# A change to a kernel

A Trainium2 kernel in Tile. Each change is traced through the code before it is run; then its result is given, and at the end why.

## The inputs

From the reference program:

~~~python
D_MODEL = 1024
BATCH = 1
SEQ = 512
DEPTH = 2
SSM_GROUP = 16
N_GROUPS = D_MODEL // SSM_GROUP
SSM_STATE = 64
N_HEADS = 16
HEAD_DIM = D_MODEL // N_HEADS
ATTN_DIM = N_HEADS * HEAD_DIM
D_FF = 4 * D_MODEL
Q_BLOCK = 128
N_A_LAYERS = DEPTH // 2
N_B_LAYERS = DEPTH - N_A_LAYERS
RMS_EPS = 1e-6
DT_MIN = 1e-3
DT_MAX = 1e-1
DEPTH_2 = 1
MEM_LEN = 256
DIFF_HEADS = 8
DIFF_HEAD_DIM = 64
DIFF_V_DIM = 2 * DIFF_HEAD_DIM
DIFF_QK_WIDTH = DIFF_HEADS * 2 * DIFF_HEAD_DIM
DIFF_WIDTH = DIFF_HEADS * DIFF_V_DIM
CONV_WIDTH = D_MODEL
CONV_K = 3
MEM_HEADS = 4
MEM_HEAD_DIM = 256
MEM_WIDTH = MEM_HEADS * MEM_HEAD_DIM
N_BRANCH = 3
D_FF_2 = 4 * D_MODEL
NORM_EPS = 1e-6
MASK_VALUE = -1e30
SPLIT_SIZES = (DIFF_QK_WIDTH, DIFF_QK_WIDTH, DIFF_WIDTH, 3 * CONV_WIDTH, MEM_WIDTH, N_BRANCH * D_MODEL)
SPLIT_POINTS = tuple(int(v) for v in np.cumsum(SPLIT_SIZES)[:-1])
PROJ_WIDTH = int(sum(SPLIT_SIZES))
_drawn_inputs = setup_inputs
def setup_inputs(seed=0):
    out = dict(first_inputs(seed))
    for name, value in second_inputs(seed + 1).items():
        if name != "x":
            out[name + "_2"] = value
    return out
def setup_inputs(seed=0):
    import zlib
    import numpy as np
    out = dict(_drawn_inputs(seed))
    spreads = {}
    factors = {'ssm_a_re': 64.0,
     'norm_mem_g_2': 8.0,
     'q_norm_g_2': 6.577,
     'k_norm_g_2': 6.163,
     'lam_k1_2': 2.997,
     'lam_q2_2': 24.141,
     'lam_k2_2': 64.0,
     'subln_g_2': 11.855,
     'mq_norm_g_2': 8.0,
     'mk_norm_g_2': 8.0,
     'norm_mlp_g_2': 3.802}
    for name, (base, spread) in spreads.items():
        noise = np.random.default_rng([zlib.crc32(name.encode()), seed]).standard_normal(out[name].shape)
        drawn = base * np.exp(spread * noise) if base else spread * noise
        out[name] = __import__('jax').numpy.asarray(drawn.astype(out[name].dtype))
    for name, factor in factors.items():
        out[name] = (out[name] * factor).astype(out[name].dtype)
    return out
~~~

## The kernel

This version passes the check below. Parts that the changes do not touch are left out, as marked.

~~~python
import math
from contextlib import ExitStack
import numpy as np
import concourse.bass as bass
import concourse.tile as tile
from concourse import mybir
F32 = mybir.dt.float32
F32R = mybir.dt.float32r
I32 = mybir.dt.int32
AF = mybir.ActivationFunctionType
ALU = mybir.AluOpType
AX = mybir.AxisListType
P = 128
S = 512
D = 1024
M = 256
EPS = 1e-6
NEG = -1e30
MAGIC = 12582912.0
LAM_INIT = 0.8 - 0.6 * math.exp(-0.3 * 0)
AHEAD = 2
UBUFS = 10
SQ = (0, 1, 2, 3)
WH = (3, 5, 7)
WO = (4, 6, 8)
NT = (1, 2, 3, 5, 7)
# ... lines 27 to 33 stand in the diff
DF = (1,)
WL = (1, 1)
FILL = (9, 0, 2, 0, 1, 1, 0, 0, 2, 3, 0, 1, 1, 0, 1, 1, 0, 0, 0, 0, 2, 0, 1, 1, 0, 0, 0, 0, 0, 1, 0, 0, 2, 0, 1, 1, 0, 0, 1, 0, 0, 0, 0, 0, 6, 0, 2, 2, 0, 2, 6, 5, 1, 3)
MULT, ADD, SUB, MAX, MIN = ALU.mult, ALU.add, ALU.subtract, ALU.max, ALU.min
C_MSK, C_SH, C_SF, C_LT, C_HM, C_END = 0, 128, 176, 224, 230, 246
GAINS = ("mlp0", "mlp1", "kv", "mix1", "fin", "mix2", "mlp2", "mem")
G_OFF = {n: 8 * i for i, n in enumerate(GAINS)}
O_QN, O_KN, O_SUB, O_MQ, O_MK, O_BG, O_CW, O_BF, O_END = 64, 65, 66, 67, 69, 71, 95, 119, 120
def const_pack():
    c = np.zeros((P, C_END), np.float32)
    r = np.arange(P)
# ... lines 45 to 66 left out
def layout(**a):
# ... lines 68 to 74 left out
    o["xT"] = c(x.T.reshape(8, P, S).transpose(1, 0, 2))
    o["xU"] = c(x.reshape(64, 8, 64, 16)[:, ::-1].transpose(1, 3, 2, 0).reshape(P, 64, 64))
    o["memT"] = c(f("mem_2")[0].T.reshape(8, P, M).transpose(1, 0, 2))
    def pair(v):
        return v.reshape((32, 2, 64) + v.shape[2:]).transpose(
            (1, 2, 0) + tuple(range(3, 1 + v.ndim))).reshape((P, 32) + v.shape[2:])
    pa = np.empty((P, 3, 32), np.float32)
    pa[:, 0] = pair(np.broadcast_to(f("ssm_log_dt")[0][:, None], (64, 64)))
    pa[:, 1] = pair(f("ssm_a_re")[0])
    pa[:, 2] = pair(f("ssm_a_im")[0])
    o["spA"] = pa
    o["spB"] = np.stack([pair(f("ssm_b_re")[0]), pair(f("ssm_b_im")[0])], axis=1)
    o["spC"] = np.stack([pair(f("ssm_c_re")[0].transpose(0, 2, 1)),
                         pair(f("ssm_c_im")[0].transpose(0, 2, 1))], axis=1)
# ... lines 89 to 96 left out
    for n, v in zip(GAINS, (f("mlp_norm")[0], f("mlp_norm")[1], f("kv_norm"), f("mix_norm")[1], f("final_norm"),
# ... lines 98 to 111 left out
    def stat(w):
        kk, n = w.shape
        return c(w.reshape(kk // D, 8, P, n // P, P).transpose(3, 0, 2, 1, 4))
    def mov(w):
        return c(w.reshape(4, 2, P, 2, S).transpose(3, 0, 2, 1, 4))
    wg = f("ssm_w_glu")[0].reshape(4, 8, 2, 16, 2 * D).transpose(0, 2, 1, 3, 4).reshape(D, 2 * D)
    o["glu"] = stat(wg)
    for l in range(2):
        o[f"w1_{l}"] = stat(f("mlp_w1")[l])
        o[f"w2_{l}"] = stat(f("mlp_w2")[l])
# ... lines 122 to 125 left out
    o["wv"] = mov(kvf[:, D:2 * D])
# ... lines 127 to 140 left out
class Ctx:
    def __init__(self, nc, tc, a):
        self.nc, self.tc, self.a = nc, tc, a
        self.es, self.pe_ = ExitStack(), ExitStack()
        self.cp = self.pool(self.es, "cp", 1)
        self.wp = self.pool(self.es, "wp", 2)
        self.sm = self.pool(self.es, "sm", 2)
        self.zp = self.pool(self.es, "zp", 16)
        self.pm = self.pool(self.es, "pm", 2, space=bass.MemoryType.PSUM)
        self.tp = self.pa = None
        self.due = []
        self.rest = nc.vector
        self.n = 0
    def pool(self, es, n, b, **k):
        return es.enter_context(self.tc.tile_pool(name=n, bufs=b, **k))
    def close(self):
        self.pe_.close()
        self.es.close()
    def nm(self, s):
        self.n += 1
        return f"{s}_{self.n}"
    def t(self, s="t", dt=F32):
        return self.tp.tile([P, S], dt, tag="t", name=self.nm(s), bufs=58 - UBUFS)
    def u(self, s="u", dt=F32):
        return self.tp.tile([P, S], dt, tag="u", name=self.nm(s), bufs=UBUFS)
    def x(self, s, dt=F32R):
        return self.zp.tile([P, S], dt, tag="z", name=self.nm(s))
    def ps(self, s="ps"):
        return self.pa.tile([P, S], F32, tag="at", name=self.nm(s))
    def psum(self, bufs, banks=0):
        self.pe_.close()
        self.pa = self.pool(self.pe_, "pa", bufs, space=bass.MemoryType.PSUM, reuse_waits="tile")
        if banks:
            t = [self.pa.tile([P, S], F32, tag=f"bank{i}", name=self.nm("bank"), bufs=1) for i in range(5)]
            self.bank = [(t[2 * i], t[2 * i + 1], t[4][:, 256 * i:256 * i + 256]) for i in range(2)]
    def acc(self, s="acc"):
        return self.pm.tile([P, S], F32, tag="acc", name=self.nm(s))
    def macc(self, s="macc"):
        return self.pq.tile([P, S], F32, tag="mem", name=self.nm(s))
# ... lines 180 to 190 left out
    def load_more(self):
        nc = self.nc
        nc.sync.dma_start(self.cst, self.a["cst"])
        nc.scalar.copy(self.ident_r, self.ident)
        nc.scalar.copy(self.mask_r, self.cst[:, C_MSK:C_MSK + 128])
        nc.scalar.copy(self.sel, self.cst[:, C_SH:C_LT])
    def gain(self, n):
        return self.pc[:, G_OFF[n]:G_OFF[n] + 8]
# ... lines 199 to 211 left out
    def rsqrt(self, out, ms, pool, shape):
        y = pool.tile(shape, F32, name=self.nm("rq_y"), tag=f"rq_y{shape[1]}")
        p = pool.tile(shape, F32, name=self.nm("rq_p"), tag=f"rq_p{shape[1]}")
        self.newton(out, ms, y, p)
    def exp(self, out, x, pool, shape):
        v = self.nc.vector
        w = shape[1]
        mk = lambda n, dt=F32: pool.tile(shape, dt, name=self.nm(n), tag=f"{n}{w}")
        k, r, acc, xc, sc = mk("ek"), mk("er"), mk("ea"), mk("ex"), mk("es", I32)
        v.tensor_scalar(xc, x, -87.0, 88.0, MAX, MIN)
# ... lines 222 to 227 left out
            v.scalar_tensor_tensor(acc, acc, 1.0 / f, r, ADD, MULT)
        v.tensor_scalar(sc, k, 127.0, 8388608.0, ADD, MULT)
        v.scalar_tensor_tensor(out, acc, 1.0, sc.bitcast(F32), ADD, MULT)
    def hilo(self, src, hi, lo):
        self.nc.scalar.copy(hi, src)
        self.nc.vector.tensor_tensor(lo, src, hi.bitcast(F32), SUB)
    def raw(self, ap):
        w = self.wp.tile([P, 8, 128], F32, tag="wraw", name=self.nm("wraw"), bufs=4)
        self.nc.sync.dma_start(w.rearrange("p a b -> p (a b)"), ap.rearrange("p a b -> p (a b)"))
        return w
    def plan(self):
# ... lines 239 to 245 stand in the diff
        v("wv", 0, "kv")
        o.append(("wf", (0, 0), "kv"))
        v("wv", 1, "kv")
        for m in range(8):
            o.append(("wk", (m, 0), "kv"))
            o.append(("wq", (m, 0), "mix1"))
        o.extend(("wo", (m, 0), None) for m in range(8))
        mlp(1)
        v("wvd", 0, None)
        v("wvd", 1, None)
        win = lambda m: o.append(("win", (m, 0), None))
# ... lines 257 to 261 left out
        o.extend(("wao", (m, 0), None) for m in range(8))
        for n in range(24):
            win((24, 40, 32)[n % 3] + n // 3)
        for br, w in ((2, "wmo"), (1, "wco")):
            for m in range(8):
                win(56 + 8 * br + m)
                o.append((w, (m, 0), None))
        o.extend(("woo", (m, 0), None) for m in range(8))
        mlp(2)
        self.order, self.used, self.now, self.ready, self.steps, self.at = o, 0, 0, {}, [], []
        t = 0
# ... lines 273 to 285 stand in the diff
        if gain is not None:
            sh = list(ap.shape)
            o = sh[1] * idx[1]
            f = w.rearrange("p a b -> p (a b)").rearrange("p (a b) -> p a b", a=sh[1])
            g = self.gain(gain)[:, o:o + sh[1]] if sh[1] < 8 else self.gain(gain)
            self.nc.gpsimd.tensor_tensor(f, f, g.unsqueeze(2).to_broadcast(sh), MULT)
        self.ready[i] = self.wide(w, self.rest)
    def wide(self, w, e):
        hi = self.hp.tile([P, 8, 128], F32R, tag="whi", name=self.nm("whi"), bufs=AHEAD + 2)
        lo = self.hp.tile([P, 8, 128], F32R, tag="wlo", name=self.nm("wlo"), bufs=AHEAD + 2)
        self.nc.scalar.copy(hi, w)
        e.tensor_tensor(lo, w, hi.bitcast(F32), SUB)
        return hi, lo
    def narrow(self, w, e):
        hi, lo = (self.t(n, F32R).rearrange("p (a b) -> p a b", b=128) for n in ("nhi", "nlo"))
        self.nc.scalar.copy(hi, w)
        e.tensor_tensor(lo, w, hi.bitcast(F32), SUB)
        return hi, lo
    def combine(self, i, name, idx):
# ... lines 305 to 316 stand in the diff
            g_.tensor_tensor(q(B[0], 1), q(B[0], 0), q(B[0], 1), ADD)
        def s2():
            r["s1"] = self.narrow(q(B[0], 1), g_)
# ... lines 320 to 326 stand in the diff
        def s6():
            r["s3"], r["s2"] = cut(self.wide(B[0], v))
        def s7():
            r["s4"] = self.narrow(q(A[0], 1), v)
        return s0, s1, s2, s3, s4, s5, s6, s7
    def supply(self, t):
        self.now = max(self.now, t)
        while self.steps and self.steps[-1][0] <= self.now:
            self.steps.pop()[2]()
    def weights(self, key):
        assert self.order[self.used] == key, (self.order[self.used], key)
        self.supply(self.at[self.used])
        self.used += 1
        return self.ready.pop(self.used - 1) if key[2] != PAIR else self.ready[self.used - 1]
    def later(self, n, fn):
        self.due.append([n, fn])
    def tick(self):
        now = []
        for d in self.due:
            d[0] -= 1
            if d[0] <= 0:
                now.append(d)
        self.due = [d for d in self.due if d[0] > 0]
        for d in now:
            d[1]()
    def flush(self):
        while self.due:
            self.tick()
    def group(self, name, idx, xs, fold=None, p=None):
        p, run = self.begin(name, idx, xs, fold, p)
        run(0, 8 * len(idx))
        return p
    def begin(self, name, idx, xs, fold=None, p=None):
        pe = self.nc.tensor
        self.tick()
        p = self.acc() if p is None else p
        last = 8 * len(idx) - 1
        w = {}
        def run(k0, k1):
            for i in range(k0, k1):
                if i // 8 not in w:
                    w[i // 8] = self.weights((name, idx[i // 8], fold))
                hi, lo = w[i // 8]
                k = i % 8
                if k and k % 2 == 0:
                    self.supply(self.now + 1)
                xh, xl = xs[0][i], xs[1][i]
                pe.matmul(p, hi[:, k], xh, start=i == 0, stop=False)
                pe.matmul(p, hi[:, k], xl, start=False, stop=False)
                pe.matmul(p, lo[:, k], xh, start=False, stop=i == last)
        return p, run
    def tokens(self, name, xs, half, fold=None, each=None):
        pe = self.nc.tensor
        acc = [self.ps("acv") for _ in range(4)]
        for kp in range(4):
            self.tick()
            hi, lo = self.weights((name, (half, kp), fold))
            wv = [w.rearrange("p a b -> p (a b)") for w in (hi, lo)]
            for kk in range(2):
                k = 2 * kp + kk
                wh, wl = (w[:, 512 * kk:512 * kk + 512] for w in wv)
                for t in range(4):
                    tk = slice(128 * t, 128 * t + 128)
                    xh, xl = xs[0][k][:, tk], xs[1][k][:, tk]
                    pe.matmul(acc[t], xh, wh, start=k == 0, stop=False)
                    pe.matmul(acc[t], xh, wl, start=False, stop=False)
                    pe.matmul(acc[t], xl, wh, start=False, stop=k == 7)
            if each is not None:
                each(kp)
        return acc
    def split(self, h, g=None, sums=()):
        v, s_ = self.nc.vector, self.nc.scalar
        hi, lo = [], []
        acc = [self.u("ssum") for _ in sums]
        sq = [self.u("sq") for _ in range(4)] if sums else None
        for m in range(8):
            a, b = self.x("xh"), self.x("xl")
            if g is None:
                self.hilo(h[m], a, b)
# ... lines 406 to 408 left out
            hi.append(a)
            lo.append(b)
            for i, (f, e) in enumerate(sums):
                q = sq[(len(sums) * m + i) % 4] if m else acc[i]
                s_.activation(q, h[m], AF.Square, scale=1.0 if f is None else f[:, m:m + 1])
                if m:
                    e.tensor_tensor(acc[i], acc[i], q, ADD)
        return (hi, lo), acc
    def halves(self, x, e):
        hi, lo = self.t("sh", F32R), self.t("sl", F32R)
        self.nc.scalar.copy(hi, x)
        e.tensor_tensor(lo, x, hi.bitcast(F32), SUB)
        return hi, lo
    def colsum(self, acc):
        p = self.ps("csum")
        for t in range(4):
            for i, x in enumerate(acc):
# ... lines 426 to 428 left out
    def allsum(self, acc):
        p = self.ps("rbp")
        for i, x in enumerate(acc):
            self.nc.tensor.matmul(p, self.ones_r, x, start=i == 0, stop=i == 1)
        return p
    def small(self, n, w=4):
        return self.sm.tile([P, w], F32, tag=f"{n}{w}", name=self.nm(n))
    def diag(self, col):
        v = self.nc.vector
        dg, r = [], self.sm.tile([P, 2, 4], F32R, name=self.nm("dgc"), tag="dgc")
# ... lines 439 to 445 left out
    def bcast(self, dg, name="rb"):
        p = self.allsum(dg)
        rb = self.t(name)
        self.nc.scalar.copy(rb, p)
# ... lines 450 to 455 left out
    def glu(self, x, zs):
        v, s_ = self.nc.vector, self.nc.scalar
        for m in range(8):
            early = self.ps if m < 2 else self.acc
            pg = self.group("glu", [(8 + m, 0)], zs, p=early())
            th = self.t("th")
            s_.activation(th, pg, AF.Tanh, scale=0.5)
            pv = self.group("glu", [(m, 0)], zs, p=early())
# ... lines 464 to 466 left out
    def mlp(self, h, n, out=None):
        v, s_, g_, pe = self.nc.vector, self.nc.scalar, self.nc.gpsimd, self.nc.tensor
        xs, (sq,) = self.split(h, self.gain(f"mlp{n}"), ((None, EM and g_ or v),))
        R = {}
        L, H = slice(0, 256), slice(256, 512)
        def n0():
            R["q"] = self.halves(sq, g_)
        def n1():
            R["d"] = self.diag(self.rcol(self.colsum(R["q"])))
        def n2():
            R["b"] = self.bcast(R["d"])
            while pend:
                hidden(*pend.pop(0))
# ... lines 480 to 571 stand in the diff
        out = [Y[:, 0:128], Z, Y[:, 128:512], X]
        for qb in (1, 3, 0, 2):
            L = 128 * (qb + 1)
            for i, (l, r) in enumerate(pairs):
                pe.matmul(out[qb], l[:, 128 * qb:128 * qb + 128], r[:, 0:L], start=i == 0, stop=False,
                          skip_group_check=True)
            pe.matmul(out[qb][:, L - 128:L], self.ident_r, self.mask_r, start=False, stop=True,
                      skip_group_check=True)
        return out
    def softmax(self, sc, scale=None):
        v, s_ = self.nc.vector, self.nc.scalar
        X, Y, Z = (self.t(n) for n in ("px", "py", "pz"))
        o = [Y[:, 0:128], Z[:, 0:256], Y[:, 128:512], X]
        nm, su, rs = self.small("nm"), self.small("su"), self.small("rs")
        nm2 = nm if scale is None else self.small("nm2")
        for qs in ((1,), (3, 0, 2)) if scale is not None else ((1,), (3,), (0,), (2,)):
            for qb in qs:
                v.tensor_reduce(nm[:, qb:qb + 1], sc[qb], AX.X, MAX, negate=True)
            if scale is not None:
                c = slice(1, 2) if len(qs) == 1 else slice(0, 4)
                v.tensor_tensor(nm2[:, c], nm[:, c], scale[:, c], MULT)
            for qb in qs:
                c = slice(qb, qb + 1)
# ... lines 595 to 598 left out
    def transposed(self, pr, s, z=None):
        pe = self.nc.tensor
        X, Y, Z = self.bank[s]
        Z = Z if z is None else z
        o = [X, Y[:, 0:384], Z, Y[:, 384:512]]
# ... lines 604 to 607 left out
        hl = []
        for p, w in ((X, 512), (Y, 512), (Z, 256)):
            a, b = (self.t(n, F32R)[:, :w] for n in ("ph", "pl"))
            self.hilo(p, a, b)
            hl.append((a, b))
        return [hl[0], tuple(x[:, 0:384] for x in hl[1]), hl[2], tuple(x[:, 384:512] for x in hl[1])]
    def pv(self, o, pt, vh, vl):
        pe = self.nc.tensor
        for kb in range(4):
            ah, al = pt[kb]
            d = o[:, 128 * kb:512]
            pe.matmul(d, vh[kb], ah, start=kb == 0, stop=False, skip_group_check=True)
            pe.matmul(d, vh[kb], al, start=False, stop=False, skip_group_check=True)
            pe.matmul(d, vl[kb], ah, start=False, stop=kb == 3, skip_group_check=True)
    def normed(self, h, rb, g=None):
        v, xs = self.nc.vector, ([], [])
        def each(kp):
            for m in (2 * kp, 2 * kp + 1):
                n = self.u("xn")
# ... lines 627 to 632 left out
                self.hilo(n, x, y)
                xs[0].append(x)
                xs[1].append(y)
        return xs, each
    def token_parts(self, acc, rc):
        v, s_ = self.nc.vector, self.nc.scalar
# ... lines 639 to 646 left out
    def head_parts(self, acc, rc):
        v, s_ = self.nc.vector, self.nc.scalar
        out = []
        for t in range(4):
            out.append([])
            for i in range(2):
                w = self.t("vhl", F32R)
                hi, lo = (w.rearrange("p (h x d) -> p h x d", x=2, d=64)[:, :, x] for x in range(2))
                src = acc[t][:, 256 * i:256 * i + 256].rearrange("p (h d) -> p h d", d=64)
                s_.activation(hi, src, AF.Copy, scale=rc[:, t:t + 1])
                v.scalar_tensor_tensor(lo, src, rc[:, t:t + 1], hi.bitcast(F32), MULT, SUB)
                out[t].append(w)
        return out
    def pv2(self, o, pt, vs):
        pe = self.nc.tensor
        for kb in range(4):
            ah, al = pt[kb]
            c = slice(128 * kb, 512)
            pe.matmul(o[:, c], vs[kb], ah, start=kb == 0, stop=False, skip_group_check=True)
            pe.matmul(o[0:64, c], vs[kb][:, 0:64], al, start=False, stop=kb == 3, skip_group_check=True)
    def fox(self, h):
        nc, v, s_, g_, pe = self.nc, self.nc.vector, self.nc.scalar, self.nc.gpsimd, self.nc.tensor
        a = self.a
        xs, (sq,) = self.split(h, None, ((None, v),))
        c = self.cst
        lt = lambda i: c[:, C_LT + i:C_LT + i + 1]
        N = {}
        hd = self.dp.tile([8, P, S], F32, name="hd")
        def n0():
            N["q"] = self.halves(sq, v)
# ... lines 677 to 683 left out
        for i, f in zip(NF, (n0, n1, n2)):
            self.later(i, f)
        acc = self.tokens("wv", xs, 0, "kv")
        rc = N["c"]
        vs = [self.head_parts(acc, rc)]
        p = self.group("wf", [(0, 0)], xs, "kv")
        rb = N["b"]
        xn, each = self.normed(h, lambda: rb)
# ... lines 692 to 695 left out
        s_.activation(f1, f1, AF.Exp, scale=-1.0)
        s_.activation(f1, f1, AF.Ln, bias=self.ones[:, 0:1])
        v.scalar_tensor_tensor(f1, f0, 0.0, f1, MIN, SUB)
        v.tensor_tensor_scan(f0, self.ones[:, 0:1].to_broadcast([P, S]), f1, 0.0, MULT, ADD)
        fh = self.t("fh", F32R)
        s_.copy(fh, f0)
        v.tensor_tensor(f1, f0, fh.bitcast(F32), SUB)
        L, R = self.t("L"), self.t("R")
        v.tensor_scalar(L, fh.bitcast(F32), lt(0), lt(2), MULT, ADD)
        v.scalar_tensor_tensor(L, f1, lt(1), L, MULT, ADD)
        v.tensor_scalar(R, fh.bitcast(F32), lt(3), lt(5), MULT, ADD)
        v.scalar_tensor_tensor(R, f1, lt(4), R, MULT, ADD)
        ha, hb = slice(0, 64), slice(64, 128)
        qb_, kb_ = [], []
        for i in range(2):
            qa, qb = self.t("qa", F32R), self.t("qb", F32R)
            s_.copy(qa[hb], L[hb])
            s_.copy(qb[ha], L[ha])
            qb_.append((qa, qb))
            kb_.append((self.t("ka", F32R), self.t("kb", F32R)))
        vs.append(self.head_parts(self.tokens("wv", xs, 1, "kv", each), rc))
# ... lines 717 to 746 left out
        oh, ol, part = [], [], []
# ... lines 748 to 762 left out
        more = fillers()
# ... lines 764 to 773 left out
        self.rest = WL[0]and g_ or v
        with self.tc.manual_schedule(engines={mybir.EngineType.PE}):
            sf = head(0)
            for n in range(16):
# ... lines 778 to 789 left out
                pv, lo = self.ps("pv"), self.t("olo")
# ... lines 791 to 794 left out
                if i:
                    a1, b1 = self.t("oh", F32R), self.t("ol", F32R)
# ... lines 797 to 809 left out
        self.rest = v
# ... lines 811 to 813 left out
    def square_parts(self, z, fast=False):
        g_ = self.nc.gpsimd
        q, hi, lo = self.t("sq"), self.t("qh", F32R), self.t("ql", F32R)
# ... lines 817 to 823 left out
    def rms(self, qs, half, width, put, back=True, when=WH):
# ... lines 825 to 827 left out
        R = {}
# ... lines 829 to 865 left out
    def ssm(self, es):
        nc, tc, a = self.nc, self.tc, self.a
        v, g_, s_, pe = nc.vector, nc.gpsimd, nc.scalar, nc.tensor
        zq = self.pool(es, "zq", 1)
        self.mp = self.pool(es, "mp", 1)
        sp = self.pool(es, "sp", 1)
        s2 = self.pool(es, "s2", 2)
# ... lines 873 to 893 left out
        early = lambda n: self.x(n, F32).rearrange("p (a b) -> p a b", b=16)
# ... lines 895 to 900 left out
        self.room = lambda n, q: sp.tile([P, 16, 64], F32R, name=n, tag=f"xu{q}", bufs=1)
# ... lines 902 to 910 left out
        ldt, are, aim = pa[:, 0], pa[:, 1], pa[:, 2]
        T = sp.tile([P, 8, 256], F32, name="tt")
        hr, hi = (sp.tile([P, 8, 128], F32, name=f"hb{j}") for j in range(2))
# ... lines 914 to 924 left out
        def small(n, w):
            return sp.tile([P, w], F32, name=n)
        pr_ = self.ps("ssps")
        for q in range(4):
            sq = qt("sq", ("zr", "zi")[q % 2]).rearrange("p a b -> p (a b)").rearrange("p (g c) -> p g c", c=64)
# ... lines 930 to 947 left out
        for _ in range(2):
            g_.tensor_tensor(rho8, rho8, rho8, MULT)
        W = 3 * 32
# ... lines 951 to 985 left out
        nr, den, t1, t2 = small("nr", 32), small("den", 32), small("t1", 32), small("t2", 32)
        be = sp.tile([P, 2, 32], F32, name="be")
# ... lines 988 to 1010 left out
        x1 = qt("lbx", "zx")[:, 0:2].rearrange("p a b -> p (a b)").rearrange("p (j g) -> p j g", g=32)
        b0, b1 = (be[:, i:i + 1].to_broadcast([P, 8, 32]) for i in range(2))
# ... lines 1013 to 1029 left out
        def tw(n, b=1):
            return s2.tile([P, 8, 64], F32, name=self.nm(n), tag=n, bufs=b)
# ... lines 1032 to 1063 left out
        def ztaps(Q):
# ... lines 1065 to 1079 left out
            kk = s2.tile([P, 16, 16], F32, name=self.nm("kk"), tag="kk")
# ... lines 1081 to 1092 left out
        def states(Q):
            wt, kts, kk = st[Q]["w"]
# ... lines 1095 to 1109 left out
        def taps(Q):
            kk = st[Q]["k"]
# ... lines 1112 to 1160 left out
        def gelu(Q):
            y = st[Q]["y"]
            zt = [s2.tile([P, S], F32, name=self.nm("zt"), tag="zt") for _ in range(2)]
            for hf in range(2):
# ... lines 1165 to 1167 left out
                for g2 in range(2):
                    src = p.rearrange("p (j g c) -> p j g c", g=2, c=64)[:, :, g2]
# ... lines 1170 to 1178 left out
        with tc.manual_schedule(engines={mybir.EngineType.DVE, mybir.EngineType.Pool}):
            inputs(0)
            outputs(0)
            c3, s3 = (t.rearrange("p (l g) -> p l g", g=32)[:, 1:3].unsqueeze(3) for t in (cs, sn))
# ... lines 1183 to 1233 left out
    def mem_kv(self):
        nc, v, s_, g_, pe, a = self.nc, self.nc.vector, self.nc.scalar, self.nc.gpsimd, self.nc.tensor, self.a
        self.mkd = self.dp.tile([4, P, S], F32, name="mkd")
        self.mvd = self.dp.tile([4, P, S], F32, name="mvd")
        mt, first = [], None
        for i in range(4):
# ... lines 1240 to 1242 left out
            first = first or self.raw(a["wmk"][0, 0])
# ... lines 1244 to 1267 left out
        late = None
        for h in range(4):
            z = tmp("mz")
            for j in range(2):
                w = first or self.raw(a["wmk"][2 * h + j, 0])
                first = None
# ... lines 1274 to 1279 left out
                if j and late is not None:
                    late()
                    late = None
# ... lines 1283 to 1288 left out
            def late(q=q, h=h):
                p = self.macc("msum")
                colsums(p, q, 0, True, True)
                s_.copy(mks[:, :, h], p[:, 0:2])
# ... lines 1293 to 1296 left out
        hi, lo = [], []
# ... lines 1298 to 1308 left out
        for half in range(2):
            acc = [self.macc("mv") for _ in range(2)]
            for kp in range(4):
                w = self.raw(a["wmv"][half, kp]).rearrange("p a b -> p (a b)")
                wl = self.wp.tile([P, 8, 128], F32R, tag="wraw", name=self.nm("wmvl"), bufs=4).rearrange("p a b -> p (a b)")
                wh = self.scratch("wmh", ("zx", "zy")[kp % 2]).rearrange("p a b -> p (a b)")
# ... lines 1315 to 1329 left out
    def second(self, h):
        nc, v, s_, g_, pe, a = self.nc, self.nc.vector, self.nc.scalar, self.nc.gpsimd, self.nc.tensor, self.a
# ... lines 1332 to 1336 left out
        xs, (sq1, sq2) = self.split(h, gg, ((None, v), (gf, g_)))
# ... lines 1338 to 1357 left out
        N = {}
# ... lines 1359 to 1376 left out
        def n4():
            rb1 = self.bcast(N["d1"], "rb1")
            for m in range(8):
                x2 = self.t("x2")
# ... lines 1381 to 1384 left out
        acc = self.tokens("wvd", xs, 0)
        vh, vl = self.token_parts(acc, rc)
        xn, each = self.normed(h, lambda: N["b"], gg)
        acc = self.tokens("wvd", xs, 1, None, each)
# ... lines 1389 to 1391 left out
        xs = xn
# ... lines 1393 to 1397 left out
        def steps(run):
# ... lines 1399 to 1422 left out
        sq = [None] * 4
        def prepare(hd):
            b, j = hd // 2, hd % 2
            q0, q1 = zs.pop(4 * b + j)
            z = zs.pop(4 * b + 2 + j)
            p = self.rbc(rhs[b], 2 + j, False)
            v.scalar_tensor_tensor(z, z, pc[:, O_KN:O_KN + 1], p, MULT, MULT)
            k0, k1 = self.t("k0", F32R), self.t("k1", F32R)
            la, lb = kls[hd % 2]
            for k, l, src, dst in ((k0, la, ha, hb), (k1, lb, hb, ha)):
                s_.copy(k[src], z[src])
                s_.copy(k[dst], z[src])
                v.tensor_tensor(l[src], z[src], k[src].bitcast(F32), SUB)
            qk[hd] = (q0, k0, la), (q1, k1, lb)
# ... lines 1437 to 1467 left out
        more = fillers()
# ... lines 1469 to 1477 left out
        self.rest = WL[1] and g_ or v
# ... lines 1479 to 1522 left out
        self.rest = v
# ... lines 1524 to 1544 left out
        def merge(w, ins, br):
            for m in range(8):
                if (br, m) not in ths:
                    list(gate(br, m))
                th = ths.pop((br, m))
                p = self.group(w, [(m, 0)], ins)
# ... lines 1551 to 1557 left out
        for i in range(4):
# ... lines 1559 to 1561 left out
            self.hilo(t, x, y)
# ... lines 1563 to 1565 left out
        def mprepare(hd):
# ... lines 1567 to 1573 left out
            self.hilo(kr, kh, kl)
# ... lines 1575 to 1583 left out
        def conv(n):
            m, i = n // 3, n % 3
            cw = lambda k: pc[:, O_CW + 8 * k + m:O_CW + 8 * k + m + 1]
            p = self.group("win", [((24, 40, 32)[i] + m, 0)], xs)
            if i == 0:
                cv[m] = self.t("cx")
                s_.copy(cv[m], p)
            elif i == 1:
# ... lines 1592 to 1594 left out
                v.scalar_tensor_tensor(y[:, 1:], c[:, :S - 1], cw(1), y[:, 1:], MULT, ADD)
                v.scalar_tensor_tensor(y[:, 2:], c[:, :S - 2], cw(0), y[:, 2:], MULT, ADD)
                cv[m] = y
            else:
# ... lines 1599 to 1601 left out
                self.hilo(y, x, l)
# ... lines 1603 to 1605 left out
        def fill(n):
            for _ in range(n):
                jobs.pop(0)()
# ... lines 1609 to 1611 left out
        for hd in range(4):
            kh, kl, q = mqk.pop(hd)
            nm, su, rs = self.small("nm"), self.small("su"), self.small("rs")
            pts = []
            for i in range(2):
                p = self.ps("msc")
                for u in range(2):
# ... lines 1619 to 1621 left out
                    for j in range(2):
                        tq = slice(128 * qb, 128 * qb + 128)
                        jk = slice(M * j, M * j + M)
                        for l, r in ((q[j][0], kh), (q[j][0], kl), (q[j][1], kh)):
                            pe.matmul(o, l[:, tq], r[:, jk], start=n == 0, stop=n == 5, skip_group_check=True)
                            n += 1
                v.tensor_reduce(nm[:, 2 * i:2 * i + 2], p.rearrange("p (u m) -> p u m", m=M), AX.X, MAX, negate=True)
                rq = N["mq"][:, :, hd]
                v.tensor_tensor(nm[:, 2 * i:2 * i + 2], nm[:, 2 * i:2 * i + 2], rq[:, 2 * i:2 * i + 2], MULT)
                e = self.t("mp")
                for u in range(2):
                    qb = 2 * i + u
                    s_.activation(e[:, M * u:M * u + M], p[:, M * u:M * u + M], AF.Exp, bias=nm[:, qb:qb + 1],
# ... lines 1635 to 1642 left out
            for mb in range(2):
                p = self.ps("mpt")
# ... lines 1645 to 1648 left out
                self.hilo(p, x, y)
# ... lines 1650 to 1653 left out
            for dt in range(2):
                p = self.ps("mo")
                cs = slice(M * (hd % 2) + 128 * dt, M * (hd % 2) + 128 * dt + 128)
# ... lines 1657 to 1663 left out
                self.hilo(p, x, y)
# ... lines 1665 to 1674 left out
        ms_, _ = self.split(mrg)
        for m in range(8):
            p = self.group("woo", [(m, 0)], ms_)
            v.scalar_tensor_tensor(out[m], p, 0.5, out[m], MULT, ADD)
        return out
INS = ("cst", "idb", "bcs", "xT", "xU", "memT", "spA", "spB", "spC", "gd", "gB", "pcol", "lamv", "glu", "w1_0", "w2_0", "w1_1",
       "w2_1", "w1_2", "w2_2", "wk", "wv", "wf", "wq", "wo", "win", "wvd", "wmk", "wmv", "wao", "wco", "wmo", "woo")
def program(nc, tc, a):
    K = Ctx(nc, tc, a)
    K.load_consts()
    K.plan()
    K.dp = K.es.enter_context(tc.tile_pool(name="dp", bufs=1, space=bass.MemoryType.DRAM))
    with ExitStack() as es:
        K.x2d = K.dp.tile([8, P, S], F32, name="x2d")
        with tc.manual_schedule(engines={mybir.EngineType.PE}):
            zs = K.ssm(es)
    with ExitStack() as es:
        K.hp = K.pool(es, "hp", AHEAD + 1, reuse_waits="tile")
        K.ones_r = K.pool(es, "op", 1, reuse_waits="tile").tile([P, 128], F32R, name="ones_r")
        nc.scalar.copy(K.ones_r, K.ones)
        K.tp = K.pool(es, "tp", 1, reuse_waits="tile")
        K.psum(6)
        h = []
        for m in range(8):
            x = K.t("x")
            nc.sync.dma_start(x, a["xT"][:, m])
            h.append(x)
        K.glu(h, zs)
        K.mlp(h, 0)
        K.fox(h)
        K.mlp(h, 1)
        h = K.second(h)
        K.mlp(h, 2, out=a["y"])
    K.close()
def kernel(**inputs):
# ... lines 1710 to 1716 left out
    a["y"] = nc.dram_tensor("y", (P, 8, S), F32, kind="ExternalOutput").ap()
# ... lines 1718 to 1721 left out
    return np.ascontiguousarray(y.transpose(2, 1, 0).reshape(1, S, D))
~~~

## The check

Each version is built for the chip and then run in the instruction-level simulator with its race detector on. The run must end, and the outputs must be finite and agree with the reference within bounds. A version can fail by a data race, a semaphore race, a deadlock, NaN or inf, wrong values, a read of memory that it has not written, or a refusal by the build. The simulator fills memory that was never written with NaN and refuses most reads of bytes that still belong to an earlier tile. Tile gives a tile its slot at its first write; tiles of one tag take their slots in the order in which the code first writes them, while other ready work may be reordered; a deadlock over slots is found when the kernel is built.

## Change 1, to the kernel above

~~~diff
--- before.py
+++ after.py
@@ -27,7 +27,11 @@
 NF = (1, 2, 5)
 NM = (1, 2, 3)
 PAIR = "pair"
-LEAD = ((-15, -14, -13, -11, -10, -9, -7, -6), (-7, -6, -5, -4, -3, -3, -2, -1), (-9, -8, -7, -6, -5, -4, -3, -2))
+LEAD = ((-15, -14, -13, -11, -10, -9, -7, -6), (-11, -10, -9, -8, -7, -6, -4, -3), (-7, -6, -5, -4, -3, -3, -2, -1),
+        (-9, -8, -7, -6, -5, -4, -3, -2), (-9, -8, -7, -6, -5, -4, -3, -2), (-9, -8, -7, -6, -5, -4, -3, -2))
+PL = (0, 0, 0, 0, 0)
+XT = 12
+XN = ("a11", "s1", "a12")
 PAIRED = (0, 4, 1, 5, 2, 6, 3, 7)
 EM = 1
 VX = (0, 0)
@@ -239,7 +243,10 @@
         o = [("glu", (m + d, 0), None) for m in range(8) for d in (8, 0)]
         def mlp(n):
             for c in range(4):
-                o.extend((f"w1_{n}", (8 * c + m, 0), None) for m in PAIRED)
+                if c:
+                    o.extend((f"w1_{n}", (8 * c + m, 0), PAIR) for m in range(4))
+                else:
+                    o.extend((f"w1_{n}", (m, 0), None) for m in PAIRED)
                 o.extend((f"w2_{n}", (m, c), PAIR) for m in range(0, 8, 2))
         mlp(0)
         v = lambda n, half, g: o.extend((n, (half, kp), g) for kp in range(4))
@@ -273,13 +280,17 @@
         for i, (name, idx, x) in enumerate(o):
             self.at.append(t)
             if x == PAIR:
-                self.steps.extend((t + d, i, f) for d, f in zip(LEAD[min(idx[0] // 2, 2)], self.combine(i, name, idx)))
+                self.steps.extend((t + d, i, f) for d, f in zip(LEAD[self.place(name, idx)], self.combine(i, name, idx)))
                 t += 7
             else:
                 self.steps.append((t - 4 * AHEAD, i, lambda i=i, name=name, idx=idx, x=x: self.parts(i, name, idx, x)))
                 t += 4
         self.steps.sort(key=lambda x: x[0])
         self.steps.reverse()
+    def place(self, name, idx):
+        if name[:2] == "w2":
+            return (0 if idx[1] == 0 else 1) if idx[0] == 0 else 2 if idx[0] == 2 else 3
+        return 4 if idx[0] % 8 == 0 else 5
     def parts(self, i, name, idx, gain):
         ap = self.a[name][idx]
         w = self.raw(ap)
@@ -305,12 +316,13 @@
         v, g_ = self.nc.vector, self.nc.gpsimd
         r = self.ready[i] = {}
         A, B = [], []
-        half = (slice(0, 4), slice(4, 8))
+        half = (slice(0, 8, 2), slice(1, 8, 2)) if name[:2] == "w1" else (slice(0, 4), slice(4, 8))
+        both = "p (a x) b -> p x a b" if name[:2] == "w1" else "p (x a) b -> p x a b"
         q = lambda t, k: t[:, half[k]]
         def cut(hl):
             return [tuple(x[:, k] for x in hl) for k in half]
         def s0():
-            B.append(self.raw(self.a[name][idx[0] + 1, idx[1]]))
+            B.append(self.raw(self.a[name][idx[0] + (4 if name[:2] == "w1" else 1), idx[1]]))
             A.append(self.raw(self.a[name][idx]))
             r["a22"] = self.narrow(q(B[0], 1), v)
         def s1():
@@ -320,7 +332,7 @@
         def s3():
             r["a11"], r["a12"] = cut(self.wide(A[0], v))
         def s4():
-            w = B[0].rearrange("p (x a) b -> p x a b", x=2)
+            w = B[0].rearrange(both, x=2)
             v.tensor_tensor(w, w, q(A[0], 0).unsqueeze(1).to_broadcast([P, 2, 4, 128]), SUB)
         def s5():
             g_.tensor_tensor(q(A[0], 1), q(A[0], 1), q(B[0], 1), SUB)
@@ -480,92 +492,130 @@
         for i, f in zip(NM, (n0, n1, n2)):
             self.later(i, f)
         pend = []
-        part = {}
-        def hl(src, n, k, o, e=v):
-            if (n, k) not in part:
-                part[n, k] = self.t(n, F32R), self.t(n, F32R)
-            a, b = (x[:, 256 * o:256 * o + 256] for x in part[n, k])
+        def hl(src, B, n, k, o, new):
+            if (n, k) not in B:
+                B[n, k] = new(n), new(n)
+            a, b = (x[:, 256 * o:256 * o + 256] for x in B[n, k])
             s_.copy(a, src)
-            e.tensor_tensor(b, src, a.bitcast(F32), SUB)
+            v.tensor_tensor(b, src, a.bitcast(F32), SUB)
             return a, b
-        F, B = {}, {}
-        def hidden(src, k, half):
-            e = self.t("e")
-            v.scalar_tensor_tensor(e, src, 0.0, R["b"], MAX, MULT)
-            s_.activation(e, e, AF.Square)
-            if not half:
-                t = self.u("t1")
-                F[k] = e, t
-                B[11, k] = hl(e[:, L], "b1", k, 0)
-                v.tensor_tensor(t[:, L], e[:, H], e[:, L], SUB)
-                B["t1", k] = hl(t[:, L], "b1", k, 1)
-                return
-            e1, t = F.pop(k)
-            x, y = self.t("b2", F32R), self.t("b2", F32R)
+        E = [(v, g_)[i] for i in PL]
+        def first(e, B, k, new):
+            t = self.u("t1")
+            B[11, k] = hl(e[:, L], B, "b1t", k, 0, new)
+            E[0].tensor_tensor(t[:, L], e[:, H], e[:, L], SUB)
+            B["t1", k] = hl(t[:, L], B, "b1t", k, 1, new)
+            return e, t
+        def second(e1, t, e, B, k, new):
+            x, y = new("b2"), new("b2")
             self.hilo(e, x, y)
             B[21, k], B[22, k] = (x[:, L], y[:, L]), (x[:, H], y[:, H])
             z = self.u("t2")
-            v.tensor_tensor(z[:, L], e[:, H], t[:, L], SUB)
-            v.tensor_tensor(z[:, H], e[:, L], z[:, L], SUB)
-            x, y = self.t("t24", F32R), self.t("t24", F32R)
-            self.hilo(z, x, y)
+            E[1].tensor_tensor(z[:, L], e[:, H], t[:, L], SUB)
+            E[2].tensor_tensor(z[:, H], e[:, L], z[:, L], SUB)
+            x, y = new("t24"), new("t24")
+            s_.copy(x, z)
+            E[3].tensor_tensor(y, z, x.bitcast(F32), SUB)
             B["t2", k], B["t4", k] = (x[:, L], y[:, L]), (x[:, H], y[:, H])
-            v.tensor_tensor(t[:, H], e1[:, H], e[:, H], SUB)
-            B["t3", k] = hl(t[:, H], "t3", k // 2, k % 2)
-        def product(p, w, b, start, stop=False):
+            E[4].tensor_tensor(t[:, H], e1[:, H], e[:, H], SUB)
+            B["t3", k] = hl(t[:, H], B, "t3t", k // 2, k % 2, new)
+        def product(p, w, B, b, start):
             hi, lo = w
             for k in range(4):
                 xh, xl = B[b, k]
                 for i, (l, r) in enumerate(((hi, xh), (hi, xl), (lo, xh))):
                     pe.matmul(p, l[:, k], r, start=start and k == i == 0, stop=k == 3 and i == 2, skip_group_check=True)
+        def pair(key, B, sink):
+            self.tick()
+            w = self.weights(key)
+            X, Y, Z, V = self.ps("sx")[:, L], self.ps("sy")[:, L], self.ps("sz")[:, L], self.acc("sv")[:, L]
+            x1, x2 = self.u("sp"), self.u("sq")
+            for p, a, b, start, do in (
+                    (X, "a11", 11, True, lambda: sink.early(11, X, x1[:, L])),
+                    (Y, "s1", "t1", True, lambda: sink.early(22, Y, x1[:, H])),
+                    (Z, "a12", 21, True, lambda: sink.late(11, Z)),
+                    (X, "s2", "t2", False, lambda: sink.early(12, X, x2[:, L])),
+                    (V, "a22", "t4", True, lambda: sink.early(21, V, x2[:, H])),
+                    (Y, "s4", 22, False, lambda: sink.late(12, Y)),
+                    (X, "s3", "t3", False, lambda: (sink.late(22, X), sink.late(21, X)))):
+                product(p, w[a], B, b, start)
+                do()
+                if a != "s3":
+                    self.supply(self.now + 1)
+                    if a in XN:
+                        next(more, None)
+        class Add:
+            def __init__(_, h1, h2):
+                _.o = {11: h1[:, L], 12: h1[:, H], 21: h2[:, L], 22: h2[:, H]}
+            def early(_, q, p, x):
+                if q == 21:
+                    return v.tensor_tensor(_.o[q], p, _.o[q], ADD)
+                s_.copy(x, p)
+                g_.tensor_tensor(_.o[q], _.o[q], x, ADD)
+            def late(_, q, p):
+                v.tensor_tensor(_.o[q], p, _.o[q], ADD)
+        class Hidden:
+            def __init__(_, k):
+                _.k, _.x, _.e1, _.e2 = k, {}, self.t("e"), self.t("e")
+                _.o = {11: _.e1[:, L], 12: _.e1[:, H], 21: _.e2[:, L], 22: _.e2[:, H]}
+            def early(_, q, p, x):
+                _.x[q] = x
+                s_.copy(x, p)
+            def late(_, q, p):
+                o = _.o[q]
+                v.tensor_tensor(o, p, _.x[q], ADD)
+                v.scalar_tensor_tensor(o, o, 0.0, o, MAX, MULT)
+                if q == 12:
+                    _.f = first(_.e1, B, _.k, new)
+                if q == 21:
+                    second(*_.f, _.e2, B, _.k, new)
+        new = lambda n: self.t(n, F32R)
+        XB, F, B, G = {}, {}, {}, self.gain(f"mlp{n}")
+        def hidden(src, k, half):
+            e = self.t("e")
+            v.scalar_tensor_tensor(e, src, 0.0, R["b"], MAX, MULT)
+            s_.activation(e, e, AF.Square)
+            if half:
+                second(*F.pop(k), e, B, k, new)
+            else:
+                F[k] = first(e, B, k, new)
+        room = [0]
+        def place(n):
+            room[0] += 1
+            return self.t(n, F32R) if room[0] <= XT else self.x(n)
+        def prepare():
+            for k in range(4):
+                e = []
+                for m in (2 * k, 2 * k + 1):
+                    e.append(self.t("xn"))
+                    v.scalar_tensor_tensor(e[-1], h[m], G[:, m:m + 1], R["b"], MULT, MULT)
+                yield
+                f = first(e[0], XB, k, place)
+                yield
+                second(*f, e[1], XB, k, place)
+                yield
+        more = prepare()
         with self.tc.manual_schedule(engines={mybir.EngineType.PE}):
             for c in range(4):
-                for m in PAIRED:
-                    p = self.group(f"w1_{n}", [(8 * c + m, 0)], xs)
-                    if "b" in R:
-                        hidden(p, m % 4, m // 4)
-                    else:
-                        u = self.t("u")
-                        s_.copy(u, p)
-                        pend.append((u, m % 4, m // 4))
-                part.clear()
+                B.clear()
+                for k in range(4):
+                    if c:
+                        pair((f"w1_{n}", (8 * c + k, 0), PAIR), XB, Hidden(k))
+                        continue
+                    for m in (k, k + 4):
+                        p = self.group(f"w1_{n}", [(m, 0)], xs)
+                        if "b" in R:
+                            hidden(p, k, m // 4)
+                            next(more)
+                        else:
+                            u = self.t("u")
+                            s_.copy(u, p)
+                            pend.append((u, k, m // 4))
                 for m in range(0, 8, 2):
-                    self.tick()
-                    w = self.weights((f"w2_{n}", (m, c), PAIR))
-                    h1, h2 = h[m], h[m + 1]
-                    X, Y, Z, V = self.ps("sx")[:, L], self.ps("sy")[:, L], self.ps("sz")[:, L], self.acc("sv")[:, L]
-                    x1, x2 = self.u("sp"), self.u("sq")
-                    def copied(p, x, o):
-                        s_.copy(x, p)
-                        g_.tensor_tensor(o, o, x, ADD)
-                    def added(p, o):
-                        v.tensor_tensor(o, p, o, ADD)
-                    def nxt():
-                        self.supply(self.now + 1)
-                    product(X, w["a11"], 11, True)
-                    copied(X, x1[:, L], h1[:, L])
-                    nxt()
-                    product(Y, w["s1"], "t1", True)
-                    copied(Y, x1[:, H], h2[:, H])
-                    nxt()
-                    product(Z, w["a12"], 21, True)
-                    added(Z, h1[:, L])
-                    nxt()
-                    product(X, w["s2"], "t2", False)
-                    copied(X, x2[:, L], h1[:, H])
-                    nxt()
-                    product(V, w["a22"], "t4", True)
-                    added(V, h2[:, L])
-                    nxt()
-                    product(Y, w["s4"], 22, False)
-                    added(Y, h1[:, H])
-                    nxt()
-                    product(X, w["s3"], "t3", False)
-                    added(X, h2[:, H])
-                    added(X, h2[:, L])
+                    pair((f"w2_{n}", (m, c), PAIR), B, Add(h[m], h[m + 1]))
                     if c == 3 and out is not None:
-                        self.nc.sync.dma_start(out[:, m], h1)
-                        self.nc.sync.dma_start(out[:, m + 1], h2)
+                        self.nc.sync.dma_start(out[:, m], h[m])
+                        self.nc.sync.dma_start(out[:, m + 1], h[m + 1])
     def scores(self, pairs, s):
         pe = self.nc.tensor
         X, Y, Z = self.bank[s]
~~~

### Trace

1. The diff, in order.
 - Constants: `LEAD` grows to six rows. `PL`, `XT = 12` and `XN` are new.
 - `plan`: for c ≥ 1, w1 becomes four `PAIR` entries `(8 * c + m, 0)`.
 - `plan` and `place`: the new method picks the `LEAD` row, which sets when the `narrow` tiles (tag "t") are made.
 - `combine`: w1 uses even/odd halves, and its partner block is `idx[0] + 4`.
 - `mlp`: `first`, `second`, `product`, `pair`, `Add`, `Hidden` and `prepare` are new. `prepare` builds `XB` from tags "t" and "z". `Hidden` writes `e1`, `e2` and `B` in tag "t". PSUM tiles are still sx, sy, sz and sv.

2. Do the weight keys agree? For c = 0 the plan gives m = 0,4,1,5,2,6,3,7, and the code runs `for m in (k, k + 4)` with k = 0..3, which is the same order. For c = 1 the plan gives (8,0)..(11,0) and the code asks for `(8 * c + k, 0)`. For c = 3 both give 24..27. The assert in `weights` holds, and `B[0]` loads block 8c+k+4, the other output row.

3. Is the w1 algebra right? `half = (slice(0, 8, 2), slice(1, 8, 2))` makes element k of half 0 chunk 2k and of half 1 chunk 2k+1. `prepare` passes `h[2k]` to `first` and `h[2k+1]` to `second`. In s4, "p (a x) b -> p x a b" gives x = 0 the even chunks, from which the even chunks of A are subtracted, leaving a21−a11 and s1−a11. The s5 step gives a12−s2. With t1 = b12−b11, t2 = b22−t1, t4 = b21−t2 and t3 = b12−b22, the seven products are the same as for w2. The s4 operand has three free dimensions with steps 128, 256, 1, and the broadcast has 0, 256, 1. The Trainium skill gives the elementwise form three 3-D patterns, with partitions carried apart, so it fits.

4. Is the hidden value the same? Before: square of max(p,0)·rb. Now `XB` holds h·G·rb, and `v.scalar_tensor_tensor(o, o, 0.0, o, MAX, MULT)` gives max(o,0)·o. These are equal. In `Hidden`, quadrant 12 finishes at s4 and calls `first`, when 11 was finished at a12. Quadrant 22 finishes before 21, whose `late` calls `second`. Every `_.x[q]` is set by an earlier `early`.

5. Does `prepare` read `h` after `Add` changed it? `NM = (1, 2, 3)` puts `R["b"]` into R at the tick of group 3, so groups 3..8 give six `next(more)` calls: k = 0 and k = 1 complete. The w2 pair m = 0 gives calls 7..9 and reads h[4], h[5]; pair m = 2 gives 10..12 and reads h[6], h[7]. `Add` has touched only h[0..3] by then. The reads come first.

6. Is tag "z" large enough? `XB` tiles per k: b1t 2, b2 2, t24 2, and t3t 2 on even k, so 8+6+8+6 = 28. `room[0] <= XT` sends 12 to "t" and 16 to "z", whose pool has 16. `xs` holds all 16 until group 8. Place number 13 is t24 of k = 1, made by the sixth `next(more)`, which follows group 8. No "z" tile waits on a later read of `xs`.

7. Is tag "t" large enough? `bufs=58 - UBUFS` with `UBUFS = 10` is 48 slots. The tiles that stay live at the end of c = 0's w1 phase are these.
 - `h`: 8, from `K.t("x")`, updated in place until the end.
 - `B`: per k b1t 2, b2 2, t24 2, and t3t 2 for each two k. This is 8+8+8+4 = 28. All are read by every w2 pair, m = 0 to 6.
 - `XB` in "t": 12 in all, which are k = 0's eight plus b1t and b2 of k = 1. They are read by w1 pairs up to c = 3.
 Together these are exactly 48, before any `narrow` tile. The old code had 8+28 and no `XB`.

8. Must a `narrow` tile be live at the same time? `narrow` writes `self.t(n, F32R)` twice for each of a22, s1 and s4, so 6 per pair. For `(w2, (0, 0))`, `place` returns 0 and `LEAD[0]` is −15..−6. The pair begins at time 32 relative to w1's first group, so a22, s1 and s4 are made at steps 17, 19 and 26. Group 8 covers 28..31, so all six come, in code order, before `hidden` of group 8.

9. The count at `hidden` of group 8, just before call 6 of `prepare`: h 8, `R["b"]` 1, the narrow tiles 6, `XB` 10 (8 of k = 0 and b1t of k = 1), and `B` rising to 28. That is 53 against 48, without `e` or `xn`. Just before group 7's `hidden`, `B` holds 22 and `XB` 8, and the sum is 8+1+6+8+22 = 45. `xn` of k = 1 adds 2 and `e` of group 7 adds 1, which makes 48. The b1t pair of k = 3 already needs two more.

10. Can any of these be freed to let it go on? The first narrow read in the pair is s1, by product two, which runs k = 0..3 and needs `B["t1", 3]`, a tile still without a slot. The a22 tile is freed only after product five, which needs `B["t4", 3]`. `h`'s adds follow those same products, and `h` lives on after them. `XB` is read only in c ≥ 1. PE is held to code order by `manual_schedule`, so no later work can run first. `xn` and `R["b"]` can be released at most, and this still leaves 8+12+28 = 48 plus a22's two for product five.

11. Could reordering of other engines avoid it? Tiles of one tag are first written in code order, so the narrow tiles precede k = 3's tiles. Deferring `XB`'s last tiles does not help at c = 1. There all 12 of them are live until c = 3, `LEAD[1]` (−11..−3) makes the six narrow tiles before the w2 pair, and 8+12+28+6 = 54 exceeds 48. This shortage does not depend on the schedule.

12. Remaining places. Tag "u": t1 and t2, plus sp and sq of a pair, give few live tiles against 10. PSUM: three `ps` and one `acc` per pair, as before. The raw and wide tiles come from their own tags, and the w1 pairs space their steps as the w2 pairs m = 4 and m = 6 do. None of these is met before step 9.

13. Weighing. The arithmetic, the keys and the order of reads of `h` hold. The "t" tag is asked for at least 54 live tiles where 48 exist, and the PE instructions that would free one wait for tiles that have none. The forecast is a deadlock over slots, found when the kernel is built.

Verdict before the run: it deadlocks (chance of passing: 6 in 100).

### Result

The version deadlocked.

~~~text
DeadlockException: Deadlock detected!
Tile rsqr_2822_15246 (needed by I-15247, InstMemset from kernel.py::892) is waiting for a slot of tag 'rsqr' of pool 'sm' (bufs=2); all of that tag's slots are held by rsqr_2649_14489, rsqr_2719_14789.
Tile wraw_552_2988 (needed by I-2989, InstDMACopy from kernel.py::240) is waiting for a slot of tag 'wraw' of pool 'wp' (bufs=4); all of that tag's slots are held by wraw_494_2705, wraw_495_2707, wraw_522_2830, wraw_523_2832.
Tile b1t_477_2634 (needed by I-2636, InstTensorCopy from kernel.py::499) is waiting for a slot of tag 't' of pool 'tp' (bufs=48); all of that tag's slots are held by b1t_400_2338, b1t_401_2339, b1t_416_2399, b1t_417_2400, b1t_431_2459, b1t_432_2460, b1t_445_2514, b1t_446_2515, b2_403_2348, b2_404_2349, b2_425_2444, b2_426_2445, b2_447_2521, b2_448_2522, b2_461_2577, b2_462_2578, e_475_2630, nhi_439_2483, nhi_441_2500, nhi_473_2614, nlo_440_2484, nlo_442_2501, nlo_474_2615, rb_397_2332, t24_406_2355, t24_407_2356, t24_428_2451, t24_429_2452, t24_450_2528, t24_451_2529, t24_464_2584, t24_465_258 [cut]
If the tiles on a line above must be live at the same time, raise bufs= for their tag or give some of them another tag.
  line 1768, in kernel: with tile.TileContext(nc, schedule_with_timeline_sim=True) as tc:
~~~

## Trying a fix

Steps 9 to 11 found it. The line of `b1t_477_2634` is step 9's refused b1t pair of k = 3, behind `e_475_2630`, with 48 slots held; the cut list hides the rest. Step 11's 54 shows that `h`, idle between `Add` calls, must leave tag "t".

~~~diff
--- before.py
+++ after.py
@@ -493,4 +493,7 @@
             self.later(i, f)
         pend = []
+        hm = self.dp.tile([8, P, S], F32, name=f"hm{n}", tag=f"hm{n}")
+        for m in range(8):
+            self.nc.sync.dma_start(hm[m], h[m])
         def hl(src, B, n, k, o, new):
             if (n, k) not in B:
@@ -588,6 +591,7 @@
                 e = []
                 for m in (2 * k, 2 * k + 1):
-                    e.append(self.t("xn"))
-                    v.scalar_tensor_tensor(e[-1], h[m], G[:, m:m + 1], R["b"], MULT, MULT)
+                    e.append(self.u("xn"))
+                    self.nc.sync.dma_start(e[-1], hm[m])
+                    v.scalar_tensor_tensor(e[-1], e[-1], G[:, m:m + 1], R["b"], MULT, MULT)
                 yield
                 f = first(e[0], XB, k, place)
@@ -613,8 +617,16 @@
                             pend.append((u, k, m // 4))
                 for m in range(0, 8, 2):
-                    pair((f"w2_{n}", (m, c), PAIR), B, Add(h[m], h[m + 1]))
-                    if c == 3 and out is not None:
-                        self.nc.sync.dma_start(out[:, m], h[m])
-                        self.nc.sync.dma_start(out[:, m + 1], h[m + 1])
+                    h1, h2 = self.t("h1"), self.t("h2")
+                    self.nc.sync.dma_start(h1, hm[m])
+                    self.nc.sync.dma_start(h2, hm[m + 1])
+                    pair((f"w2_{n}", (m, c), PAIR), B, Add(h1, h2))
+                    if c < 3:
+                        self.nc.sync.dma_start(hm[m], h1)
+                        self.nc.sync.dma_start(hm[m + 1], h2)
+                    elif out is not None:
+                        self.nc.sync.dma_start(out[:, m], h1)
+                        self.nc.sync.dma_start(out[:, m + 1], h2)
+                    else:
+                        h[m], h[m + 1] = h1, h2
     def scores(self, pairs, s):
         pe = self.nc.tensor
~~~

With `h` in DRAM and `xn` in tag "u", c = 0 peaks at 28 + 12 + 6 + 1 = 47. For c ≥ 1 the last w1 pair needs 28 + 12 + 6 + 2 = 48, exactly the limit. A waiting `h1` or `h2` is served once product two frees s1. The risks are an unseen "t" tile kept alive by left-out code and new DRAM dependencies; passing is more likely than not. Chance of passing: 72 in 100.

The patched version passed the check.

The passing run, on the simulator and not on a chip, confirms that the patch cures the fault for the check; its hunks were not tested singly. "peaks at 47" is too low, since it leaves out `h1` and `h2`: `h1` can take the 48th slot while `h2` waits. "must leave" is too strong: tiles of `XB` could leave the tag instead, which is untested. "idle between `Add` calls" omits `prepare`. Given up is a resident `h`, which now passes through DRAM between the pairs.

## Why change 1 failed

The rule comes from the code's `bufs` and the message: a wait for a slot ends only if the work that frees one needs no tile still to be placed in that tag. The earlier kernel kept to it by count: 8 + 28 + 6 and `rb` make 43, and the two `e` tiles of group 8's `hidden` bring it to 45. The message's other two lines are likely consequences.

On a chip. The build stops while the instructions are being ordered, so no program exists and nothing reaches a chip.

The trace in hindsight. The forecast was right, for the right cause, and step 9 decided it. The 12 `XB` tiles of step 7, the steps 17, 19 and 26 of step 8, the 53 of step 9 and the 54 of step 11 also hold when recounted. Step 1 calls `product` new, though the earlier code has it and the diff only changes its arguments. Two counts are too low, without harm to the forecast. Step 7 leaves out `R["b"]`, which `prepare` still reads in the w2 pairs m = 0 and m = 2, so its "exactly 48" is 49. Step 10 lets `R["b"]` go and counts only a22's two at product five, where s4's two are live as well.

The failing build stopped before steps 3 to 5 could be tested in a run. The assert of step 2 had held as far as the code was traced, which by the name `rsqr_2822_15246` is well past `b1t_477_2634`. The patched version keeps the keys, algebra and hidden value of steps 2 to 4, and its passing run supports them. Step 5's order was run in another form: `prepare` reads `hm`, not `h`. The shortage at c = 1 in step 11 was never reached, since the failing build stopped at c = 0 and the patched version removes it.

To carry over. When a change keeps a new set of tiles live across a loop in a shared tag, add up every tile of that tag live at the tightest point, prefetched weight tiles included, and compare with `bufs`. Then check whether the instructions that free a slot themselves need a tile that has none.
